# A change to a kernel

A Trainium2 kernel in Tile for eight cores. Each change is traced through the code before it is run; then its result is given, and at the end why.

## The reference

~~~python
import jax, jax.numpy as jnp
from jax import lax
import numpy as np
D_MODEL = 1024
BATCH = 1
SEQ = 512
DEPTH = 1
N_META = 16
N_HEADS = 16
HEAD_DIM = 64
D_ATTN = N_HEADS * HEAD_DIM
D_CONV = D_MODEL
CONV_WIDTH = 31
D_FF = 4 * D_MODEL
Q_BLOCK = 128
RMS_EPS = 1e-6
LN_EPS = 1e-5
PART_SIZES = [D_ATTN, D_ATTN, D_ATTN, N_HEADS, 2 * D_CONV, D_MODEL, D_MODEL]
PART_OFFSETS = [int(o) for o in np.cumsum([0] + PART_SIZES)]
N_IN = PART_OFFSETS[-1]
kernel_name = "fox_conformer_parallel_gated_hybrid"
def rms_norm(x, g):
    xf = x.astype(jnp.float32)
    y = xf * lax.rsqrt(jnp.mean(xf * xf, axis=-1, keepdims=True) + RMS_EPS)
    return (y * g.astype(jnp.float32)).astype(x.dtype)
def layer_norm(x, g, b):
    xf = x.astype(jnp.float32)
    mu = jnp.mean(xf, axis=-1, keepdims=True)
    xc = xf - mu
    var = jnp.mean(xc * xc, axis=-1, keepdims=True)
    y = xc * lax.rsqrt(var + LN_EPS) * g.astype(jnp.float32) + b.astype(jnp.float32)
    return y.astype(x.dtype)
def forgetting_attention(q, k, v, fg_logit):
    T = q.shape[1]
    scale = HEAD_DIM ** -0.5
    log_f = jax.nn.log_sigmoid(fg_logit.astype(jnp.float32))
    cum = jnp.transpose(jnp.cumsum(log_f, axis=1), (0, 2, 1))
    starts = [0] + list(range(N_META, T, Q_BLOCK))
    ends = starts[1:] + [T]
    outs = []
    for q0, q1 in zip(starts, ends):
        s = jnp.einsum('bqhd,bkhd->bhqk', q[:, q0:q1], k[:, :q1]).astype(jnp.float32) * scale
        s = s + cum[:, :, q0:q1, None] - cum[:, :, None, :q1]
        causal = jnp.arange(q0, q1)[:, None] >= jnp.arange(q1)[None, :]
        s = jnp.where(causal, s, -jnp.inf)
        p = jax.nn.softmax(s, axis=-1).astype(v.dtype)
        outs.append(jnp.einsum('bhqk,bkhd->bqhd', p, v[:, :q1]))
    return jnp.concatenate(outs, axis=1)
def causal_depthwise_conv(u, w, b):
    C = u.shape[-1]
    y = lax.conv_general_dilated(
        u, w[:, None, :].astype(u.dtype), window_strides=(1,),
        padding=((CONV_WIDTH - 1, 0),), dimension_numbers=('NWC', 'WIO', 'NWC'),
        feature_group_count=C)
    return y + b.astype(u.dtype)
def setup_float32(seed: int = 0) -> dict:
    key = jax.random.key(0)
    ks = jax.random.split(key, 20)
    nrm = lambda k, shape, fan_in: jax.random.normal(k, shape, jnp.float32) * (fan_in ** -0.5)
    gain = lambda k, shape: 1.0 + 0.02 * jax.random.normal(k, shape, jnp.float32)
    small = lambda k, shape: 0.02 * jax.random.normal(k, shape, jnp.float32)
    return {
        "x": jax.random.normal(ks[0], (BATCH, SEQ, D_MODEL), jnp.float32),
        "meta_tokens": jax.random.normal(ks[1], (N_META, D_MODEL), jnp.float32),
        "norm_mix_gain": gain(ks[2], (DEPTH, D_MODEL)),
        "w_in": nrm(ks[3], (DEPTH, D_MODEL, N_IN), D_MODEL),
        "b_forget": jax.random.uniform(ks[4], (DEPTH, N_HEADS), jnp.float32, 1.0, 6.0),
        "w_attn_out": nrm(ks[5], (DEPTH, D_ATTN, D_MODEL), D_ATTN),
        "b_glu": small(ks[6], (DEPTH, 2 * D_CONV)),
        "conv_dw_w": nrm(ks[7], (DEPTH, CONV_WIDTH, D_CONV), CONV_WIDTH),
        "conv_dw_b": small(ks[8], (DEPTH, D_CONV)),
        "conv_ln_gain": gain(ks[9], (DEPTH, D_CONV)),
        "conv_ln_bias": small(ks[10], (DEPTH, D_CONV)),
        "w_conv_out": nrm(ks[11], (DEPTH, D_CONV, D_MODEL), D_CONV),
        "b_conv_out": small(ks[12], (DEPTH, D_MODEL)),
        "w_out": nrm(ks[13], (DEPTH, D_MODEL, D_MODEL), D_MODEL),
        "norm_mlp_gain": gain(ks[14], (DEPTH, D_MODEL)),
        "w_mlp_up": nrm(ks[15], (DEPTH, D_MODEL, D_FF), D_MODEL),
        "w_mlp_down": nrm(ks[16], (DEPTH, D_FF, D_MODEL), D_FF),
        "final_norm_gain": gain(ks[17], (D_MODEL,)),
    }
def reference_float32(x, meta_tokens, norm_mix_gain, w_in, b_forget, w_attn_out, b_glu,
              conv_dw_w, conv_dw_b, conv_ln_gain, conv_ln_bias, w_conv_out, b_conv_out,
              w_out, norm_mlp_gain, w_mlp_up, w_mlp_down, final_norm_gain):
    B = x.shape[0]
    meta = jnp.broadcast_to(meta_tokens[None].astype(x.dtype), (B, N_META, D_MODEL))
    h_res = jnp.concatenate([meta, x], axis=1)
    T = h_res.shape[1]
    o = PART_OFFSETS
    for l in range(DEPTH):
        hn = rms_norm(h_res, norm_mix_gain[l])
        w_l = w_in[l]
        part = lambda i: hn @ w_l[:, o[i]:o[i + 1]]
        q = part(0).reshape(B, T, N_HEADS, HEAD_DIM)
        k = part(1).reshape(B, T, N_HEADS, HEAD_DIM)
        v = part(2).reshape(B, T, N_HEADS, HEAD_DIM)
        fg = part(3) + b_forget[l]
        glu_in = part(4) + b_glu[l]
        gate_attn = jax.nn.sigmoid(part(5))
        gate_conv = jax.nn.sigmoid(part(6))
        a = forgetting_attention(q, k, v, fg).reshape(B, T, D_ATTN) @ w_attn_out[l]
        u = glu_in[..., :D_CONV] * jax.nn.sigmoid(glu_in[..., D_CONV:])
        c = causal_depthwise_conv(u, conv_dw_w[l], conv_dw_b[l])
        c = jax.nn.silu(layer_norm(c, conv_ln_gain[l], conv_ln_bias[l]))
        c = c @ w_conv_out[l] + b_conv_out[l]
        h_res = h_res + (gate_attn * a + gate_conv * c) @ w_out[l]
        hn = rms_norm(h_res, norm_mlp_gain[l])
        h_res = h_res + jnp.square(jax.nn.relu(hn @ w_mlp_up[l])) @ w_mlp_down[l]
    y = rms_norm(h_res, final_norm_gain)
    return y[:, N_META:]
_drawn_inputs = setup_float32
def setup_float32(seed=0):
    import zlib
    import numpy as np
    out = dict(_drawn_inputs(seed))
    spreads = {}
    factors = {'norm_mix_gain': 5.721,
     'b_glu': 7.921,
     'conv_dw_b': 14.712,
     'conv_ln_gain': 27.247,
     'conv_ln_bias': 27.649,
     'b_conv_out': 19.56,
     'norm_mlp_gain': 8.851,
     'final_norm_gain': 8.203}
    for name, (base, spread) in spreads.items():
        noise = np.random.default_rng([zlib.crc32(name.encode()), seed]).standard_normal(out[name].shape)
        drawn = base * np.exp(spread * noise) if base else spread * noise
        out[name] = __import__('jax').numpy.asarray(drawn.astype(out[name].dtype))
    for name, factor in factors.items():
        out[name] = (out[name] * factor).astype(out[name].dtype)
    return out
def setup_inputs():
    return {k: jnp.asarray(v).astype(jnp.bfloat16) for k, v in setup_float32(0).items()}
def reference(**inputs):
    out = reference_float32(**{k: v.astype(jnp.float32) for k, v in inputs.items()})
    return jax.tree.map(lambda v: v.astype(jnp.bfloat16), out)
~~~

## The kernel

This version passes the check below. Parts that the changes do not touch are left out, as marked.

~~~python
import contextlib
from concourse import mybir
import concourse.bass as bass
import concourse.tile as tile
BF = mybir.dt.bfloat16
F32 = mybir.dt.float32
ACT = mybir.ActivationFunctionType
OP = mybir.AluOpType
AX = mybir.AxisListType
C8 = ("core_a", "core_b", "hbm")
G = [list(range(8))]
NEG = -1.0e30
def input_shard_spec():
    return {
        "w_mlp_up": (None, None, C8),
        "w_mlp_down": (None, C8, None),
        "conv_dw_w": (None, None, C8),
        "conv_dw_b": (None, C8),
        "b_forget": (None, C8),
    }
def kernel(tc, ins, outs):
    nc = tc.nc
    out = outs[0][0]
    P = 128
    x = ins["x"][0]
    w_in = ins["w_in"][0]
    E = mybir.EngineType
# ... lines 28 to 34 stand in the diff
            return pp.tile(shape, dt, name="ps", tag="ps")
        xt = [T([P, 1024], BF, f"xt{i}") for i in range(4)]
        xm = T([16, 1024], BF, "xm")
# ... lines 38 to 53 stand in the diff
            t = T([P, 8, n], BF, name)
            nc.sync.dma_start(out=t[:], in_=wr[:, :, bass.ds(col, n)])
            return t
        wvf = T([P, 8, 130], BF, "wvf")
        nc.sync.dma_start(out=wvf[:, :, 0:128], in_=wr[:, :, bass.ds(pid * 128 + 2048, 128)])
        nc.sync.dma_start(out=wvf[:, :, 128:130], in_=wr[:, :, bass.ds(pid * 2 + 3072, 2)])
        wgb = wload("wgb", pid * 128 + 4112)
        wga = wload("wga", pid * 128 + 3088)
        nc.sync.dma_start(out=sv2[32:34, :],
                          in_=ins["b_glu"][0].rearrange("(a c) -> a c", a=2)[:, bass.ds(pid * 128, 128)])
        wk = wload("wk", pid * 128 + 1024)
        nc.sync.dma_start(out=sv2[0:8, :], in_=rows("norm_mlp_gain"))
        nc.sync.dma_start(out=sv2[8:16, :], in_=rows("conv_ln_gain"))
        nc.sync.dma_start(out=sv2[16:24, :], in_=rows("conv_ln_bias"))
        nc.sync.dma_start(out=sv2[24:32, :], in_=rows("b_conv_out"))
        wq = wload("wq", pid * 128)
        wg = wload("wg", pid * 256 + 5136, 256)
        xo = T([64, 1024], BF, "xo")
        xv = x.rearrange("(t r q) d -> t r q d", r=8, q=16)
        for t in range(4):
            nc.sync.dma_start(out=xo[t * 16:(t + 1) * 16, :], in_=x[bass.ds(pid * 16 + t * 128, 16), :])
        class Big:
            def __init__(self, name, src, kk, n):
                self.t = T([P, kk, n], BF, name)
                v = src.rearrange("(k p) n -> p k n", p=P)
                self.todo = [(self.t[:, k, c:c + 512], v[:, k, c:c + 512]) for k in range(kk) for c in range(0, n, 512)]
            def go(self, n=99):
                for _ in range(min(n, len(self.todo))):
                    o, i_ = self.todo.pop(0)
                    nc.sync.dma_start(out=o, in_=i_)
        Wao = Big("wao", ins["w_attn_out"][0], 8, 1024)
        Wco = Big("wco", ins["w_conv_out"][0], 8, 1024)
        Wup = Big("wup", ins["w_mlp_up"][0], 8, 512)
        Wo = Big("wo", ins["w_out"][0], 8, 1024)
        Wdn = Big("wdn", ins["w_mlp_down"][0], 4, 1024)
        wao, wco, wup, wo, wdn = (b.t for b in (Wao, Wco, Wup, Wo, Wdn))
# ... lines 90 to 104 stand in the diff
            inc = cc.remote_dma_broadcast_einops(dst, src, remote_sem=sem, **kw)
            cc.wait_inc(sem, inc, acquire=[dst])
        A2A = dict(rearrange="R p S f -> S p R f")
        identf = T([P, P], F32, "identf")
        nc.gpsimd.memset(identf[:], 0.0)
        nc.gpsimd.affine_select(out=identf[:], in_=identf[:], compare_op=OP.not_equal, fill=1.0, base=0,
                                pattern=[[-1, P]], channel_multiplier=1)
        zer = T([P, 528], BF, "zer")
        nc.vector.memset(zer[:], 0.0)
        ones = T([P, P], BF, "ones")
        nc.vector.memset(ones[:], 1.0)
        onesf = T([P, P], F32, "onesf")
        nc.vector.memset(onesf[:], 1.0)
        ident = T([P, P], BF, "ident")
        nc.vector.tensor_copy(ident[:], identf[:])
        mh = T([P, 5], F32, "mh")
        nc.vector.memset(mh[:], -0.5)
        ss = T([P, 5], F32, "ss")
        nc.vector.memset(ss[:], 1.0)
        rs = T([P, 5], F32, "rs")
        junk = T([P, 1024], BF, "junk")
# ... lines 126 to 138 stand in the diff
        nc.vector.memset(prf[:, 4, :], 0.0)
        epsc = T([P, 1], F32, "epsc")
        nc.vector.memset(epsc[:], 1e-6)
        nc.scalar.activation(out=junk[:, 0:1], in_=onesf[:, 0:1], func=ACT.Sqrt)
# ... lines 143 to 164 stand in the diff
                                    base=2 - f, pattern=[[-4, 9], [1, 4]], channel_multiplier=1)
        nc.gpsimd.affine_select(out=sel[:, :, 36:37], in_=sel[:, :, 36:37], compare_op=OP.not_equal, fill=1.0,
# ... lines 167 to 179 stand in the diff
                nc.tensor.matmul(wu[:], lhsT=zer[:, 0:P], rhs=zer[:, 0:512], start=True, stop=True)
        warm(6)
        def sumsq(i, n, t, eng):
            if eng == "a":
                nc.scalar.activation(out=junk[0:n, :], in_=t[:], func=ACT.Square, accum_out=ss[0:n, i:i + 1])
            else:
                nc.vector.scalar_tensor_tensor(out=junk2[0:n, :], in0=t[:], scalar=1.0, in1=t[:], op0=OP.mult,
                                               op1=OP.mult, accum_out=ss[0:n, i:i + 1])
        hn = T([P, 8, 528], BF, "hn")
        misc = PS([P, 288], BF)
        psm = misc[:, 0:128].rearrange("p (k q) -> p k q", q=16)
        svp = misc[:, 128:136]
        wsp = PS([P, 4, 37])
        pst = [[PS([P, 4, 256], BF) for _ in range(2)] for _ in range(2)]
        def tr(i):
            for k in range(8):
                nc.tensor.transpose(pst[i // 2][k // 4][:, k % 4, (i % 2) * 128:(i % 2) * 128 + 128],
                                    xt[i][:, k * 128:(k + 1) * 128], ident[:])
# ... lines 198 to 236 stand in the diff
                                    in1=wS[:, g, 0:36].unsqueeze(2).to_broadcast([P, 36, 32]), op=OP.mult)
        nc.scalar.activation(out=rs[:], in_=ss[:], func=ACT.Sqrt, bias=epsc[:], scale=1.0 / 1024)
        nc.vector.reciprocal(rs[:], rs[:])
        nc.scalar.activation(out=junk[:, 0:1], in_=onesf[:, 0:1], func=ACT.Exp)
        for g in range(4):
            mkband(g)
        def proj(w, meta=None):
            a = PS([P, 512])
            for k in range(8):
                nc.tensor.matmul(a[:], lhsT=w[:, k], rhs=hn[:, k, 16:528], start=(k == 0), stop=(k == 7))
            if meta is not None:
                for k in range(8):
                    nc.tensor.matmul(meta, lhsT=w[:, k], rhs=hn[:, k, 0:16], start=(k == 0), stop=(k == 7))
            return a
        v1 = PS([P, 3, 130])
        v2 = PS([P, 2, 130])
        for i in range(5):
            o = v1[:, i, :] if i < 3 else v2[:, i - 3, :]
            c0 = 16 + i * 128 if i < 4 else 0
            for k in range(8):
                nc.tensor.matmul(o, lhsT=hn[:, k, c0:c0 + 128], rhs=wvf[:, k, :], start=(k == 0), stop=(k == 7))
        mt = PS([P, 6, 16])
# ... lines 259 to 270 left out
        vparts = ((v1[:], 128, 0, 3), (v2[:, 0:1, :], 128, 3, 4), (v2[0:16, 1:2, :], 16, 4, 5))
        for (src, n, i0, i1) in vparts:
# ... lines 273 to 281 left out
        nc.scalar.activation(out=junk[:, 0:1], in_=mh[:, 0:1], func=ACT.Exp)
        gm = proj(wgb, mt[:, 1, :])
        R = T([P, 528], F32, "R")
        rp = PS([P, 512])
        for i in range(5):
            n = 128 if i < 4 else 16
            o = rp[:, i * 128:(i + 1) * 128] if i < 4 else mt[:, 3, :]
            for e in range(2):
                nc.tensor.matmul(o, lhsT=ones[:], rhs=rd[:, e, i, 0:n], start=(e == 0), stop=(e == 1))
        nc.vector.tensor_copy(R[:, 16:528], rp[:])
        nc.vector.tensor_copy(R[:, 0:16], mt[:, 3, :])
        svp2 = PS([P, 34], BF)
        nc.tensor.transpose(svp2[:], sv2[:], ident[0:34, 0:34])
        svc = T([P, 34], F32, "svc")
        nc.vector.tensor_copy(svc[:], svp2[:])
        g_mlp, ln_g, ln_b, b_co = (svc[:, 8 * j:8 * j + 8] for j in range(4))
# ... lines 298 to 300 left out
        gbs = T([P, 528], F32, "gbs")
        gt = T([P, 528], F32, "gt")
        ga_s = T([P, 528], F32, "ga_s")
# ... lines 304 to 312 stand in the diff
        nc.vector.tensor_scalar(out=nlf[:, 4, :], in0=nlf[:, 4, :], scalar1=m16[:], scalar2=None, op0=OP.mult)
        nc.vector.tensor_copy(prf[:, 0, :], nlf[:, 4, :])
        for i in range(3):
            nc.vector.tensor_tensor(out=prf[:, i + 1, :], in0=prf[:, i, :], in1=nlf[:, i, :], op=OP.add)
        am = proj(wga, mt[:, 2, :])
        nc.vector.tensor_tensor(out=ga_s[:, 16:528], in0=am[:], in1=R[:, 16:528], op=OP.mult)
        nc.vector.tensor_tensor(out=ga_s[:, 0:16], in0=mt[:, 2, :], in1=R[:, 0:16], op=OP.mult)
        nc.vector.tensor_scalar(out=ga_s[:], in0=ga_s[:], scalar1=bga, scalar2=None, op0=OP.add)
        nc.vector.scalar_tensor_tensor(out=ub[:, :, 4:136].rearrange("p f m -> p m f"),
                                       in0=gt[:].rearrange("p (m f) -> p m f", f=4), scalar=1.0,
                                       in1=ga_s[:].rearrange("p (m f) -> p m f", f=4), op0=OP.add, op1=OP.mult)
# ... lines 324 to 326 left out
        Wao.go()
        Wco.go(10)
        km = proj(wk, mt[:, 0, :])
# ... lines 330 to 335 stand in the diff
        for s_ in range(3):
            for h in range(2):
                nc.vector.tensor_copy(hlp[:, :, CR[h] + s_], res[:, :, h])
            if s_ < 2:
                for h in range(2):
                    nc.vector.tensor_tensor(out=res[:, :, h], in0=res[:, :, h], in1=hlp[:, :, CR[h] + s_],
                                            op=OP.subtract)
        for h in range(2):
# ... lines 344 to 369 stand in the diff
            nc.tensor.matmul(r1[:, i * 128:(i + 1) * 128], lhsT=hlp[:, i, :], rhs=ident[:], start=True, stop=True)
        nc.tensor.matmul(r2[:], lhsT=hlp[:, 4, :], rhs=ident[:, 0:16], start=True, stop=True)
        for h in range(2):
# ... lines 373 to 381 stand in the diff
                    nc.tensor.matmul(cv[:, g % 2, :], lhsT=band[:, g, dl * 4:dl * 4 + 4, :].rearrange("p f c -> p (f c)"),
                                     rhs=U[:, g, dl:dl + 128], start=(dl == 0), stop=(dl == 8))
            for g in (2 * gp, 2 * gp + 1):
# ... lines 385 to 453 stand in the diff
                                    in1=rc[:, h, :].unsqueeze(2).to_broadcast([P, 4, 64]), op=OP.mult)
        def bc(a):
# ... lines 456 to 463 stand in the diff
        mu = T([P, 64], F32, "mu")
        nc.vector.tensor_scalar(out=mu[:], in0=mus[:], scalar1=1.0 / 1024, scalar2=None, op0=OP.mult)
        xc = T([P, 8, 64], F32, "xc")
        nc.vector.tensor_tensor(out=xc[:].rearrange("p r (w f) -> p r f w", f=4),
# ... lines 468 to 507 stand in the diff
            nc.scalar.activation(out=th[:, ks], in_=xg[:, ks], func=ACT.Tanh, scale=0.5)
        for hf in range(2):
            ks = slice(hf * 4, hf * 4 + 4)
            nc.vector.scalar_tensor_tensor(out=cs[:, ks], in0=th[:, ks], scalar=1.0, in1=xg[:, ks], op0=OP.add,
                                           op1=OP.mult)
        nc.sync.dma_start(out=hold[:], in_=aA[0:1, 0, 0:16])
        Wo.go()
        Wup.go()
        Wdn.go()
        nc.sync.dma_start(out=fgt[:], in_=ins["final_norm_gain"].rearrange("(k o f) -> k o f", k=8, o=1)
                          .to_broadcast([8, 16, P]))
        for k in range(8):
            nc.scalar.activation(out=wup[:, k, :], in_=wup[:, k, :], func=ACT.Copy, scale=g_mlp[:, k:k + 1])
        az = T([P, 8, 64], F32, "az")
        zz = T([P, 8, 64], BF, "zz")
        cz = T([P, 8, 64], F32, "cz")
        def own(w, src, mm0):
            o = PS([P, 4, 64])
            for m in range(4):
                for k in range(8):
                    nc.tensor.matmul(o[:, m, :], lhsT=w[:, k, (mm0 + m) * 128:(mm0 + m + 1) * 128], rhs=src[:, k, :],
                                     start=(k == 0), stop=(k == 7))
            return o
        nc.scalar.activation(out=junk[:, 0:1], in_=ss[:, 0:1], func=ACT.Sqrt)
# ... lines 532 to 544 stand in the diff
        for hf, co in enumerate(cos):
            ms = slice(hf * 4, hf * 4 + 4)
            nc.vector.tensor_tensor(out=gc2[:, ms, :], in0=gc2[:, ms, :], in1=co[:], op=OP.mult)
            nc.vector.tensor_tensor(out=zz[:, ms, :], in0=cz[:, ms, :], in1=gc2[:, ms, :], op=OP.add)
        ho = PS([P, 8, 64])
        for hf in range(2):
            for m in range(8):
                for k in range(hf * 4, hf * 4 + 4):
                    nc.tensor.matmul(ho[:, m, :], lhsT=wo[:, k, m * 128:(m + 1) * 128], rhs=zz[:, k, :],
                                     start=(k == 0 and m == 0), stop=(k == 7), skip_group_check=True)
        warm(6)
        hb = [T([P, 8, 16], BF, f"hb{t}") for t in range(4)]
        hk = [T([P, 8, 16], F32, f"hk{t}") for t in range(4)]
        for dst in (hb, hk):
            for t in range(4):
                ts_ = slice(t * 16, t * 16 + 16)
                nc.vector.scalar_tensor_tensor(out=dst[t][:], in0=ho[:, :, ts_], scalar=0.5, in1=xoT[:, :, ts_],
# ... lines 562 to 569 stand in the diff
            nc.gpsimd.tensor_copy(selt[:, d, d * 16:(d + 1) * 16], id16[:])
        bsel = T([P, P], F32, "bsel")
        nc.vector.tensor_copy(bsel[:].rearrange("p (d q) -> p d q", q=16), id16[:].unsqueeze(1).to_broadcast([P, 8, 16]))
# ... lines 573 to 576 left out
        def up(t):
            u = PS([P, 4, P])
# ... lines 579 to 585 left out
        def down(t):
            part = T([P, 1024], BF, f"part{t}")
            cuts = (0, 512, 1024) if t < 3 else (0, 512, 768, 1024)
            for n_, (c0, c1) in enumerate(zip(cuts, cuts[1:])):
                y = PS([P, 512])
                for m in range(4):
                    nc.tensor.matmul(y[:, 0:c1 - c0], lhsT=ff[t][:, m, :], rhs=wdn[:, m, c0:c1], start=(m == 0),
                                     stop=(m == 3))
                if n_ % 2 == 0:
                    nc.vector.tensor_copy(part[:, c0:c1], y[:, 0:c1 - c0])
                else:
                    nc.scalar.copy(part[:, c0:c1], y[:, 0:c1 - c0])
            send(rec[t][:], part[:], rearrange="R (S q) d -> S (R q) d")
# ... lines 599 to 606 stand in the diff
        hQ = T([P, 4, P], F32, "hQ")
        def hstat2():
            msp = PS([P, 4])
            nc.tensor.matmul(msp[:], lhsT=bsel[:], rhs=hs_[:], start=True, stop=True)
            ms = T([P, 4], F32, "ms")
            nc.vector.tensor_scalar(out=ms[:], in0=msp[:], scalar1=1.0 / 1024, scalar2=1e-6, op0=OP.mult, op1=OP.add)
            nc.vector.reciprocal(r2_[:], ms[:])
            nc.vector.tensor_tensor(out=hQ[:], in0=hN[:], in1=ms[:].unsqueeze(2).to_broadcast([P, 4, P]), op=OP.mult)
        yf = [T([P, P], F32, f"yf{t}") for t in range(4)]
        fr = [T([P, 1], F32, f"fr{t}") for t in range(4)]
        def fin1(t):
            fin = PS([P, P])
            nc.tensor.matmul(fin[:], lhsT=identf[:], rhs=hQ[:, t, :], start=True, stop=False)
            for d in range(8):
                nc.tensor.matmul(fin[:], lhsT=selt[:, d, :], rhs=rec[t][:, d * 128:(d + 1) * 128], start=False,
                                 stop=(d == 7))
            fs = T([P, 1], F32, f"fs{t}")
            nc.scalar.activation(out=junk[:, 0:P], in_=fin[:], func=ACT.Square, scale=r2_[:, t:t + 1], accum_out=fs[:])
# ... lines 625 to 654 left out
~~~

## The check

Each version is built for the chip and then run in the instruction-level simulator with its race detector on. The run must end, and the outputs must be finite and agree with the reference within bounds. A version can fail by a data race, a semaphore race, a deadlock, NaN or inf, wrong values, a read of memory that it has not written, or a refusal by the build. The simulator fills memory that was never written with NaN and refuses most reads of bytes that still belong to an earlier tile. Tile gives a tile its slot at its first write; tiles of one tag take their slots in the order in which the code first writes them, while other ready work may be reordered; a deadlock over slots is found when the kernel is built.

## Change 1, to the kernel above

~~~diff
--- before.py
+++ after.py
@@ -28,7 +28,8 @@
     with tc.sbuf_pool(name="sb", bufs=1) as sb, tc.psum_pool(name="ps", bufs=8) as pp, \
             tc.manual_schedule(engines={E.PE, E.DVE, E.Activation, E.Pool}), contextlib.ExitStack() as stack:
         SHARE = {"part0": "xt0", "part1": "xt1", "part2": "xt2", "part3": "xt3", "az": "wk", "cz": "wq", "hN": "wgb",
-                 "hT": "wga", "selt": "xm", "xg": "gbs", "xc": "ga_s", "th": "gt", "hQ": "wvf", "gc2": "ggs0"}
+                 "hT": "wga", "selt": "xm", "xg": "gbs", "xc": "ga_s", "th": "gt", "hQ": "wvf", "gc2": "ggs0",
+                 "PTa0": "xt0", "PTa1": "xt1", "PTb0": "xt2", "PTb1": "xt3"}
         def T(shape, dt, name):
             return sb.tile(shape, dt, name=name, tag=SHARE.get(name, name))
         def PS(shape, dt=F32):
@@ -38,16 +39,15 @@
         sv = T([8, P], BF, "sv")
         sv2 = T([34, P], BF, "sv2")
         dwr = T([32, P], BF, "dwr")
-        for i in range(4):
+        for i in range(2):
             nc.sync.dma_start(out=xt[i][:], in_=x[i * 128:(i + 1) * 128, :])
         def rows(name):
             return ins[name][0].rearrange("(k p) -> k p", p=P)
         nc.scalar.dma_start(out=sv[:], in_=rows("norm_mix_gain"))
+        for i in range(2, 4):
+            nc.scalar.dma_start(out=xt[i][:], in_=x[i * 128:(i + 1) * 128, :])
         nc.scalar.dma_start(out=xm[:], in_=ins["meta_tokens"][:, :])
         bfg = T([P, 2], BF, "bfg")
-        nc.scalar.dma_start(out=bfg[:], in_=ins["b_forget"][0:1, :].to_broadcast([P, 2]))
-        nc.scalar.dma_start(out=dwr[0:31, :], in_=ins["conv_dw_w"][0])
-        nc.scalar.dma_start(out=dwr[31:32, :], in_=ins["conv_dw_b"][:, :])
         pid = nc.sync.partition_id()
         wr = w_in.rearrange("(k p) n -> p k n", p=P)
         def wload(name, col, n=128):
@@ -90,15 +90,14 @@
         Wao.go(12)
         fgt = T([P, P], BF, "fgt")
         cA = T([P, 8, 64], BF, "cA")
-        gA = T([P, 16, 64], BF, "gA")
+        gA = [T([P, 8, 64], BF, f"gA{n}") for n in range(2)]
         aA = T([P, 8, 64], BF, "aA")
         HN = [T([P, 8, 8, 16], BF, f"HN{t}") for t in range(4)]
         rec = [T([P, 1024], BF, f"rec{t}") for t in range(4)]
         Y = [T([P, 8, P], BF, f"Y{t}") for t in range(4)]
         HNd = [h[:].rearrange("p r k q -> p r (k q)") for h in HN]
-        gAd = gA[:].rearrange("p (s a) f -> p s (a f)", a=2)
-        cc = stack.enter_context(tc.collective(replica_groups=G, sems=15, shared_outs=[
-            cA[:], gAd, aA[:]] + HNd + [r[:] for r in rec] + [y[:] for y in Y]))
+        cc = stack.enter_context(tc.collective(replica_groups=G, sems=16, shared_outs=[
+            cA[:], gA[0][:], gA[1][:], aA[:]] + HNd + [r[:] for r in rec] + [y[:] for y in Y]))
         sems = iter(cc.sems)
         def send(dst, src, **kw):
             sem = next(sems)
@@ -126,13 +125,8 @@
         junk2 = T([P, 1024], BF, "junk2")
         ub = T([P, 4, 136], BF, "ub")
         nc.vector.memset(ub[:, :, 0:4], 0.0)
-        vb = T([P, 5, 2, 128], BF, "vb")
-        nc.vector.memset(vb[:, 4], 0.0)
-        nc.vector.memset(vb[:, 0:4, :, 64:66], 1.0)
-        nc.vector.memset(vb[0:16, 4, :, 64:66], 1.0)
-        pt4 = [T([P, 512], BF, f"pt{h}4") for h in range(2)]
-        for t in pt4:
-            nc.vector.memset(t[:], 0.0)
+        vb = T([P, 4, 2, 66], BF, "vb")
+        nc.vector.memset(vb[:, :, :, 64:66], 1.0)
         z = T([P, 5, 2], F32, "z")
         nc.vector.memset(z[:], 0.0)
         prf = T([P, 5, 2], F32, "prf")
@@ -143,22 +137,21 @@
         kz = T([P, 2, 528], BF, "kz")
         qz = T([P, 2, 512], BF, "qz")
         CR = (64, 0)
-        MR = (96, 32)
         trif = T([P, P], F32, "trif")
         nc.gpsimd.affine_select(out=trif[:], in_=onesf[:], compare_op=OP.is_ge, fill=0.0, base=0,
                                 pattern=[[1, P]], channel_multiplier=-1)
         maskn = T([P, P], BF, "maskn")
         nc.gpsimd.affine_select(out=maskn[:], in_=zer[:, 0:P], compare_op=OP.is_ge, fill=NEG, base=0,
                                 pattern=[[-1, P]], channel_multiplier=1)
-        maskt = T([P, P], BF, "maskt")
-        nc.gpsimd.affine_select(out=maskt[:], in_=zer[:, 0:P], compare_op=OP.is_ge, fill=NEG, base=0,
-                                pattern=[[1, P]], channel_multiplier=-1)
         i32 = T([P, 32], BF, "i32")
         nc.vector.tensor_copy(i32[0:32, :], identf[0:32, 0:32])
         nc.vector.tensor_copy(i32[32:64, :], identf[32:64, 32:64])
         nc.vector.tensor_copy(i32[64:96, :], identf[64:96, 64:96])
         nc.vector.tensor_copy(i32[96:128, :], identf[96:128, 96:128])
         sel = T([32, 4, 37], BF, "sel")
+        nc.gpsimd.dma_start(out=dwr[0:31, :], in_=ins["conv_dw_w"][0])
+        nc.gpsimd.dma_start(out=dwr[31:32, :], in_=ins["conv_dw_b"][:, :])
+        nc.gpsimd.dma_start(out=bfg[:], in_=ins["b_forget"][0:1, :].to_broadcast([P, 2]))
         nc.gpsimd.memset(sel[:], 0.0)
         for f in range(4):
             nc.gpsimd.affine_select(out=sel[0:31, f, 0:36], in_=sel[0:31, f, 0:36], compare_op=OP.not_equal, fill=0.5,
@@ -167,13 +160,21 @@
                                 base=-31, pattern=[[0, 4], [0, 1]], channel_multiplier=1)
         nc.gpsimd.memset(kz[:], 0.0)
         nc.gpsimd.memset(qz[:], 0.0)
+        for h in range(2):
+            nc.gpsimd.memset(qz[CR[h]:CR[h] + 3, h, :], 1.0)
         hlp = T([P, 5, P], BF, "hlp")
         nc.gpsimd.memset(hlp[:], 0.0)
-        nmp = T([P, 4, P], BF, "nmp")
-        nc.gpsimd.memset(nmp[:], 0.0)
         m16 = T([P, 1], F32, "m16")
         nc.vector.memset(m16[:], 0.0)
         nc.vector.memset(m16[0:16, :], 1.0)
+        id16 = T([P, 16], F32, "id16")
+        nc.vector.reduce_sum(id16[:], identf[:].rearrange("p (r q) -> p q r", q=16), axis=AX.X)
+        id8 = T([P, 8], F32, "id8")
+        nc.vector.reduce_sum(id8[:], identf[:].rearrange("p (r q) -> p r q", q=16), axis=AX.X)
+        repl = T([P, 8, 16], BF, "repl")
+        nc.vector.tensor_copy(repl[:], ident[:, 0:16].unsqueeze(1).to_broadcast([P, 8, 16]))
+        vbm = T([P, 8, 66], BF, "vbm")
+        nc.vector.tensor_copy(vbm[:, :, 64:66], id8[:].unsqueeze(2).to_broadcast([P, 8, 2]))
         def warm(n):
             wu = PS([P, 512])
             for _ in range(n):
@@ -198,39 +199,35 @@
         def evac(a):
             for k in range(8):
                 o, i_ = hn[:, k, 16 + a * 256:272 + a * 256], pst[a][k // 4][:, k % 4, :]
-                if k < 4:
+                if k < 5:
                     nc.vector.tensor_scalar(out=o, in0=i_, scalar1=g_mix[:, k:k + 1], scalar2=None, op0=OP.mult)
                 else:
                     nc.scalar.activation(out=o, in_=i_, func=ACT.Copy, scale=g_mix[:, k:k + 1])
-        tr(0)
         nc.tensor.transpose(svp, sv[:], ident[0:8, 0:8])
-        sumsq(0, 128, xt[0], "d")
         g_mix = T([P, 8], F32, "g_mix")
         nc.vector.tensor_copy(g_mix[:], svp)
+        tr(0)
+        sumsq(0, 128, xt[0], "d")
         tr(1)
-        sumsq(1, 128, xt[1], "a")
         evac(0)
+        tr(2)
+        for k in range(8):
+            nc.tensor.transpose(psm[:, k, :], xm[:, k * 128:(k + 1) * 128], ident[0:16, 0:16])
+        tr(3)
         for f in range(4):
             for g in range(4):
                 nc.tensor.matmul(wsp[f * 32:(f + 1) * 32, g, :], lhsT=dwr[:].rearrange("j (c g) -> j g c", g=4)[:, g, :],
                                  rhs=sel[:, f, :], start=True, stop=True, tile_position=(0, f * 32))
-        wS = T([P, 4, 37], F32, "wS")
-        nc.vector.tensor_copy(wS[:], wsp[:])
-        for k in range(8):
-            nc.tensor.transpose(psm[:, k, :], xm[:, k * 128:(k + 1) * 128], ident[0:16, 0:16])
-        tr(2)
-        warm(1)
-        tr(3)
         warm(4)
-        sumsq(2, 128, xt[2], "d")
         evac(1)
         nc.vector.tensor_tensor(out=hn[:, :, 0:16], in0=psm, in1=g_mix[:].unsqueeze(2).to_broadcast([P, 8, 16]),
                                 op=OP.mult)
+        wS = T([P, 4, 37], F32, "wS")
+        nc.vector.tensor_copy(wS[:], wsp[:])
+        sumsq(1, 128, xt[1], "d")
+        sumsq(2, 128, xt[2], "a")
         sumsq(3, 128, xt[3], "a")
         sumsq(4, 16, xm, "d")
-        def rpow(o, i, s1, s2):
-            nc.vector.tensor_scalar(out=o, in0=i, scalar1=s1, scalar2=s2, op0=OP.mult, op1=OP.add)
-            nc.gpsimd.tensor_tensor(out=o, in0=o, in1=mh[0:o.shape[0], 0:o.shape[1]], op=OP.pow)
         band = T([P, 4, 36, 32], BF, "band")
         def mkband(g):
             nc.gpsimd.tensor_tensor(out=band[:, g], in0=i32[:].unsqueeze(1).to_broadcast([P, 36, 32]),
@@ -304,9 +301,12 @@
         nc.vector.tensor_tensor(out=gbs[:, 16:528], in0=gm[:], in1=R[:, 16:528], op=OP.mult)
         nc.vector.tensor_tensor(out=gbs[:, 0:16], in0=mt[:, 1, :], in1=R[:, 0:16], op=OP.mult)
         nc.scalar.activation(out=gt[:], in_=gbs[:], func=ACT.Tanh, bias=bgb2[:], scale=0.5)
-        for h in range(2):
-            nc.scalar.activation(out=qz[CR[h]:CR[h] + 3, h, :], in_=zer[CR[h]:CR[h] + 3, 0:512], func=ACT.Copy, bias=1.0)
-            nc.scalar.activation(out=kz[MR[h]:MR[h] + 1, h, :], in_=zer[MR[h]:MR[h] + 1, :], func=ACT.Copy, bias=1.0)
+        for i in range(4):
+            src = v1[:, i, 0:128] if i < 3 else v2[:, 0, 0:128]
+            nc.scalar.activation(out=vb[:, i, :, 0:64], in_=src.rearrange("p (h d) -> p h d", h=2), func=ACT.Copy,
+                                 scale=rs[:, i:i + 1])
+        vmb = T([P, 128], BF, "vmb")
+        nc.scalar.activation(out=vmb[:], in_=v2[:, 1, 0:128], func=ACT.Copy, scale=rs[:, 4:5])
         nlf = T([P, 5, 2], F32, "nlf")
         nc.vector.scalar_tensor_tensor(out=nlf[:], in0=z[:], scalar=0.0, in1=e1[:], op0=OP.min, op1=OP.subtract)
         nc.vector.tensor_scalar(out=nlf[:], in0=nlf[:], scalar1=-1.0, scalar2=None, op0=OP.mult)
@@ -330,6 +330,14 @@
         ncp = PS([P, 5, 2])
         nc.tensor.matmul(ncp[:], lhsT=trif[:], rhs=nlf[:], start=True, stop=False)
         nc.tensor.matmul(ncp[:], lhsT=onesf[:], rhs=prf[:], start=False, stop=True)
+        vmp = PS([P, P])
+        nc.tensor.matmul(vmp[:], lhsT=repl[:].rearrange("p u m -> p (u m)"), rhs=vmb[:], start=True, stop=True)
+        vm = T([P, 128], F32, "vm")
+        nc.scalar.copy(vm[:], vmp[:])
+        nc.gpsimd.tensor_tensor(out=vbm[:].rearrange("p (h i) d -> p h i d", h=2)[:, :, :, 0:64],
+                                in0=vm[:].rearrange("p (h d) -> p h d", h=2).unsqueeze(2).to_broadcast([P, 2, 4, 64]),
+                                in1=id8[:].rearrange("p (h i) -> p h i", h=2).unsqueeze(3).to_broadcast([P, 2, 4, 64]),
+                                op=OP.mult)
         qm = proj(wq)
         res = T([P, 5, 2], F32, "res")
         nc.vector.tensor_copy(res[:], ncp[:])
@@ -344,26 +352,19 @@
             hs = slice(h * 64, h * 64 + 64)
             nc.vector.tensor_tensor(out=kz[hs, h, 16:528], in0=km[hs, :], in1=R[hs, 16:528], op=OP.mult)
             nc.vector.tensor_tensor(out=kz[hs, h, 0:16], in0=mt[hs, 0, :], in1=R[hs, 0:16], op=OP.mult)
-        for h in range(2):
-            hs = slice(h * 64, h * 64 + 64)
             nc.vector.scalar_tensor_tensor(out=qz[hs, h, :], in0=qm[hs, :], scalar=0.125, in1=R[hs, 16:528],
                                            op0=OP.mult, op1=OP.mult)
-        for (src, n, i0, i1) in vparts:
-            nc.vector.tensor_tensor(out=vb[0:n, i0:i1, :, 0:64],
-                                    in0=src[:, :, 0:128].rearrange("p i (h d) -> p i h d", h=2),
-                                    in1=rs[0:n, i0:i1].unsqueeze(2).unsqueeze(3).to_broadcast([n, i1 - i0, 2, 64]),
-                                    op=OP.mult)
         def perm(ap):
             return ap.rearrange("p (t r q) -> p t r q", r=8, q=16)
         def perm_out(ap):
             return ap.rearrange("p r (t q) -> p t r q", q=16)
-        gg = T([P, 8, 2, 64], BF, "gg")
+        gg = [T([P, 8, 64], BF, f"gg{n}") for n in range(2)]
         ggs = [T([P, 512], F32, f"ggs{n}") for n in range(2)]
         def gate(n_):
             g = proj(wg[:, :, n_ * 128:(n_ + 1) * 128])
             nc.vector.tensor_tensor(out=ggs[n_][:], in0=g[:], in1=R[:, 16:528], op=OP.mult)
-            nc.scalar.activation(out=gg[:, :, n_, :].rearrange("p r (t q) -> p t r q", q=16), in_=perm(ggs[n_][:]),
-                                 func=ACT.Tanh, scale=0.5)
+            nc.scalar.activation(out=perm_out(gg[n_][:]), in_=perm(ggs[n_][:]), func=ACT.Tanh, scale=0.5)
+            send(gA[n_][:], gg[n_][:], **A2A)
         r1 = PS([P, 512])
         r2 = PS([P, 16])
         for i in range(4):
@@ -373,9 +374,9 @@
             rr = slice(CR[h], CR[h] + 3)
             nc.scalar.copy(kz[rr, h, 16:528], r1[rr, :])
             nc.scalar.copy(kz[rr, h, 0:16], r2[rr, :])
-        gate(0)
         cvs = T([P, 4, 8, 16], BF, "cvs")
-        for gp in range(2):
+        cft = T([P, 4, 8, 16], BF, "cft")
+        def conv(gp):
             cv = PS([P, 2, P])
             for g in (2 * gp, 2 * gp + 1):
                 for dl in range(9):
@@ -385,69 +386,50 @@
                 nc.scalar.activation(out=cvs[:, g].rearrange("p r (t m) -> p t r m", m=4),
                                      in_=cv[:, g % 2, :].rearrange("p (t r m) -> p t r m", r=8, m=4), func=ACT.Identity,
                                      bias=wS[:, g, 36:37])
-        cft = T([P, 4, 8, 16], BF, "cft")
-        for f in range(4):
-            (nc.sync if f < 2 else nc.gpsimd).dma_start(out=cft[:, f], in_=cvs[f * 32:(f + 1) * 32].rearrange("c g r w -> c g (r w)"))
-        Wco.go()
-        mx = T([P, 8], F32, "mx")
-        mmx = T([P, 8], F32, "mmx")
-        sm = PS([P, 8, 16])
-        nm = T([P, 8], F32, "nm")
-        for h in range(2):
-            for i in range(4):
-                n = (i + 1) * 128
-                c = h * 4 + i
-                q = qz[:, h, i * 128:(i + 1) * 128]
+        nmx = T([P, 2, 5], F32, "nmx")
+        pq = T([P, 8, 528], BF, "pq")
+        pm = T([P, 8, 16], BF, "pm")
+        PTa = [T([P, 1024], BF, f"PTa{h}") for h in range(2)]
+        PTb = [T([P, 512], BF, f"PTb{h}") for h in range(2)]
+        def scores(h, i):
+            q = qz[:, h, i * 128:(i + 1) * 128]
+            n = 144 + i * 128
+            cuts = ((0, n),) if i < 3 else ((0, 272), (272, 528))
+            ss_ = []
+            for (a, b) in cuts:
                 s = PS([P, 512])
-                nc.tensor.matmul(s[:, 0:n], lhsT=q, rhs=kz[:, h, 16:16 + n], start=True, stop=False)
-                nc.tensor.matmul(s[:, n - 128:n], lhsT=ident[:], rhs=maskn[:], start=False, stop=True)
-                nc.tensor.matmul(sm[:, c, :], lhsT=q, rhs=kz[:, h, 0:16], start=True, stop=True)
-                nc.vector.reduce_max(mx[:, c:c + 1], s[:, 0:n], axis=AX.X)
-        nc.vector.reduce_max(mmx[:], sm[:], axis=AX.X)
-        nc.vector.tensor_tensor(out=nm[:], in0=mx[:], in1=mmx[:], op=OP.max)
-        for h in range(2):
-            nc.vector.tensor_scalar(out=nmp[:, :, MR[h]], in0=nm[:, h * 4:h * 4 + 4], scalar1=-1.0, scalar2=None,
-                                    op0=OP.mult)
-        g1 = proj(wg[:, :, 128:256])
-        mrs = [PS([P, 512]) for _ in range(2)]
-        for m_ in mrs:
-            for i in range(4):
-                nc.tensor.matmul(m_[:, i * 128:(i + 1) * 128], lhsT=nmp[:, i, :], rhs=ident[:], start=True, stop=True)
-        nc.scalar.copy(qz[96:97, 0, :], mrs[0][96:97, :])
-        nc.vector.tensor_copy(qz[32:33, 1, :], mrs[1][32:33, :])
-        nc.vector.tensor_tensor(out=ggs[1][:], in0=g1[:], in1=R[:, 16:528], op=OP.mult)
-        cT = T([P, 8, 4, 16], BF, "cT")
-        nc.scalar.copy(cT[:].rearrange("p r f w -> p f r w"), cft[:])
-        send(cA[:], cT[:].rearrange("p r f w -> p r (f w)"), **A2A)
-        hold = T([1, 16], BF, "hold")
-        nc.sync.dma_start(out=hold[:], in_=cT[0:1, 0, 0, :])
-        Wo.go(12)
-        xop = PS([P, 8, 64], BF)
-        for k in range(8):
-            nc.tensor.transpose(xop[:, k, :], xo[:, k * 128:(k + 1) * 128], ident[0:64, 0:64])
-        pts = [[], []]
-        def st(h, js):
-            for j in js:
-                kk, c0, q0 = (128, 16 + j * 128, j * 128) if j < 4 else (16, 0, 0)
-                n = 512 - q0
-                s = PS([P, 512])
-                nc.tensor.matmul(s[:, 0:n], lhsT=kz[:, h, c0:c0 + 128], rhs=qz[:, h, q0:512], start=True,
-                                 stop=(j == 4))
-                if j < 4:
-                    nc.tensor.matmul(s[:, 0:128], lhsT=ident[:], rhs=maskt[:], start=False, stop=True)
-                t = T([P, n], BF, f"pt{h}{j}") if j < 4 else pt4[h]
-                nc.scalar.activation(out=t[0:kk, :], in_=s[0:kk, 0:n], func=ACT.Exp)
-                pts[h].append((j, kk, q0, t))
+                last = b == n
+                nc.tensor.matmul(s[:, 0:b - a], lhsT=q, rhs=kz[:, h, a:b], start=True, stop=not last)
+                if last:
+                    nc.tensor.matmul(s[:, b - a - 128:b - a], lhsT=ident[:], rhs=maskn[:], start=False, stop=True)
+                ss_.append((s, a, b))
+            for n_, (s, a, b) in enumerate(ss_):
+                c = i + n_
+                nc.vector.tensor_reduce(out=nmx[:, h, c:c + 1], in_=s[:, 0:b - a], axis=AX.X, op=OP.max, negate=True)
+            if i == 3:
+                nc.vector.tensor_tensor(out=nmx[:, h, 3:4], in0=nmx[:, h, 3:4], in1=nmx[:, h, 4:5], op=OP.min)
+            if h == 1 and i == 0:
+                nc.scalar.activation(out=pm[:, 4, :], in_=s[:, 0:16], func=ACT.Exp, bias=nmx[:, h, i:i + 1])
+            for (s, a, b) in ss_:
+                nc.scalar.activation(out=pq[:, h * 4 + i, a:b], in_=s[:, 0:b - a], func=ACT.Exp, bias=nmx[:, h, i:i + 1])
+        def tposed(h, i, j):
+            return PTa[h][:, (512 if i == 2 else 0) + j * 128:][:, 0:128] if i > 1 else \
+                PTb[h][:, (256 if i == 0 else 0) + j * 128:][:, 0:128]
+        def tpos(h, i, tp, off):
+            for j in range(i + 1):
+                nc.tensor.transpose(tp[:, off + j * 128:off + (j + 1) * 128], pq[:, h * 4 + i, 16 + j * 128:144 + j * 128],
+                                    ident[:])
         an = T([P, 4, P], BF, "an")
         rc = T([P, 2, 4], F32, "rc")
-        def pv(h):
-            o = PS([P, 4, 66])
+        ptm = T([P, P], BF, "ptm")
+        def pv(h, o, i):
+            for j in range(i + 1):
+                nc.tensor.matmul(o[:, i, :], lhsT=tposed(h, i, j), rhs=vb[:, j, h, :], start=(i == 3 and j == 0),
+                                 stop=False, skip_group_check=True)
+        def pvm(h, o):
             for i in range(4):
-                use = [e for e in pts[h] if e[0] == 4 or e[0] <= i]
-                for n_, (j, kk, q0, t) in enumerate(use):
-                    nc.tensor.matmul(o[:, i, :], lhsT=t[:, i * 128 - q0:i * 128 - q0 + 128], rhs=vb[:, j, h, 0:66],
-                                     start=(n_ == 0), stop=(n_ == len(use) - 1))
-            return o
+                nc.tensor.matmul(o[:, i, :], lhsT=ptm[:], rhs=vbm[:, h * 4 + i, :], start=False, stop=(i == 3),
+                                 skip_group_check=True)
         def pvn(h, o):
             nc.vector.reciprocal(rc[:, h, :], o[:, :, 64])
             nc.vector.tensor_tensor(out=an[:, :, h * 64:(h + 1) * 64], in0=o[:, :, 0:64],
@@ -456,8 +438,57 @@
             return a.unsqueeze(1).to_broadcast([P, 8, 64])
         def bcf(a):
             return a.unsqueeze(2).to_broadcast([P, 8, 64])
-        st(0, (4, 0, 1, 2, 3))
-        st(1, (4, 0))
+        for i in (3, 2, 1, 0):
+            scores(0, i)
+        nc.gpsimd.tensor_copy(pm[:, 0:4, :], pq[:, 0:4, 0:16])
+        conv(0)
+        for i in (3, 2, 1, 0):
+            scores(1, i)
+            if i == 1:
+                nc.gpsimd.tensor_copy(pm[:, 5:8, :], pq[:, 5:8, 0:16])
+        conv(1)
+        for f in range(4):
+            (nc.sync if f < 2 else nc.gpsimd).dma_start(out=cft[:, f], in_=cvs[f * 32:(f + 1) * 32].rearrange("c g r w -> c g (r w)"))
+        Wco.go()
+        os_ = [PS([P, 4, 66]) for _ in range(2)]
+        for h in range(2):
+            ta = PS([P, 1024], BF)
+            tpos(h, 3, ta, 0)
+            nc.vector.tensor_copy(PTa[h][:, 0:512], ta[:, 0:512])
+            tpos(h, 2, ta, 512)
+            nc.scalar.copy(PTa[h][:, 512:896], ta[:, 512:896])
+            tb = PS([P, 1024], BF)
+            tpos(h, 1, tb, 0)
+            tpos(h, 0, tb, 256)
+            if h == 1:
+                nc.tensor.transpose(tb[:, 512:640], pm[:].rearrange("p u m -> p (u m)"), ident[:])
+            nc.vector.tensor_copy(PTb[h][:, 0:384], tb[:, 0:384])
+            if h == 1:
+                nc.scalar.copy(ptm[:], tb[:, 512:640])
+            for i in (3, 2, 1, 0):
+                pv(h, os_[h], i)
+        for h in range(2):
+            pvm(h, os_[h])
+        cT = T([P, 8, 4, 16], BF, "cT")
+        nc.vector.tensor_copy(cT[:].rearrange("p r f w -> p f r w"), cft[:])
+        send(cA[:], cT[:].rearrange("p r f w -> p r (f w)"), **A2A)
+        hold = T([1, 16], BF, "hold")
+        nc.sync.dma_start(out=hold[:], in_=cT[0:1, 0, 0, :])
+        Wo.go(12)
+        for h in range(2):
+            pvn(h, os_[h])
+        atp = PS([P, 512], BF)
+        for i in range(4):
+            nc.tensor.transpose(atp[:, i * 128:(i + 1) * 128], an[:, i, :], ident[:])
+        aT = T([P, 8, 64], BF, "aT")
+        nc.vector.tensor_copy(perm_out(aT[:]), perm(atp[:]))
+        send(aA[:], aT[:], **A2A)
+        gate(0)
+        xop = PS([P, 8, 64], BF)
+        for k in range(8):
+            nc.tensor.transpose(xop[:, k, :], xo[:, k * 128:(k + 1) * 128], ident[0:64, 0:64])
+        xoT = T([P, 8, 64], F32, "xoT")
+        nc.scalar.copy(xoT[:], xop[:])
         mus = PS([P, 64])
         for k in range(8):
             nc.tensor.matmul(mus[:], lhsT=ones[:], rhs=cA[:, k, :], start=(k == 0), stop=(k == 7))
@@ -468,40 +499,22 @@
                                 in0=cA[:].rearrange("p r (f w) -> p r f w", f=4),
                                 in1=mu[:].rearrange("p (f w) -> p f w", f=4).unsqueeze(1).to_broadcast([P, 8, 4, 16]),
                                 op=OP.subtract)
-        st(1, (1, 2, 3))
-        nc.scalar.activation(out=gg[:, :, 1, :].rearrange("p r (t q) -> p t r q", q=16), in_=perm(ggs[1][:]),
-                             func=ACT.Tanh, scale=0.5)
-        xoT = T([P, 8, 64], F32, "xoT")
-        nc.scalar.copy(xoT[:], xop[:])
-        o0 = pv(0)
         sq = T([P, 8, 64], BF, "sq")
-        nc.vector.tensor_tensor(out=sq[:], in0=xc[:], in1=xc[:], op=OP.mult)
+        nc.scalar.activation(out=sq[:], in_=xc[:], func=ACT.Square)
         xg = T([P, 8, 64], F32, "xg")
-        nc.gpsimd.tensor_tensor(out=xg[:], in0=xc[:], in1=bcf(ln_g), op=OP.mult)
-        pvn(0, o0)
-        o1 = pv(1)
-        pvn(1, o1)
-        vs = PS([64, 1])
+        nc.vector.tensor_tensor(out=xg[:], in0=xc[:], in1=bcf(ln_g), op=OP.mult)
+        rvb = PS([P, 64])
         for k in range(8):
-            nc.tensor.matmul(vs[:], lhsT=sq[:, k, :], rhs=ones[:, 0:1], start=(k == 0), stop=(k == 7))
-        rv = T([64, 1], F32, "rv")
-        rpow(rv[:], vs[:], 1.0 / 1024, 1e-5)
-        atp = PS([P, 512], BF)
-        for i in range(4):
-            nc.tensor.transpose(atp[:, i * 128:(i + 1) * 128], an[:, i, :], ident[:])
-        aT = T([P, 8, 64], BF, "aT")
-        nc.vector.tensor_copy(perm_out(aT[:]), perm(atp[:]))
-        send(aA[:], aT[:], **A2A)
-        rvd = T([64, 64], F32, "rvd")
-        nc.vector.tensor_scalar(out=rvd[:], in0=identf[0:64, 0:64], scalar1=rv[:], scalar2=None, op0=OP.mult)
-        rvb = PS([P, 64])
-        nc.tensor.matmul(rvb[:], lhsT=onesf[0:64, :], rhs=rvd[:], start=True, stop=True)
-        send(gAd, gg[:].rearrange("p s a f -> p s (a f)"), **A2A)
+            nc.tensor.matmul(rvb[:], lhsT=ones[:], rhs=sq[:, k, :], start=(k == 0), stop=(k == 7))
+        rv = T([P, 64], F32, "rv")
+        nc.vector.tensor_scalar(out=rv[:], in0=rvb[:], scalar1=1.0 / 1024, scalar2=1e-5, op0=OP.mult, op1=OP.add)
+        nc.gpsimd.tensor_tensor(out=rv[:], in0=rv[:], in1=mh[:, 0:1].to_broadcast([P, 64]), op=OP.pow)
+        gate(1)
         th = T([P, 8, 64], F32, "th")
         cs = T([P, 8, 64], BF, "cs")
         for hf in range(2):
             ks = slice(hf * 4, hf * 4 + 4)
-            nc.vector.tensor_tensor(out=xg[:, ks], in0=xg[:, ks], in1=rvb[:].unsqueeze(1).to_broadcast([P, 4, 64]),
+            nc.vector.tensor_tensor(out=xg[:, ks], in0=xg[:, ks], in1=rv[:].unsqueeze(1).to_broadcast([P, 4, 64]),
                                     op=OP.mult)
             nc.vector.tensor_tensor(out=xg[:, ks], in0=xg[:, ks], in1=ln_b[:, ks].unsqueeze(2).to_broadcast([P, 4, 64]),
                                     op=OP.add)
@@ -532,13 +545,13 @@
         warm(6)
         aos = [own(wao, aA, hf * 4) for hf in range(2)]
         gc2 = T([P, 8, 64], F32, "gc2")
-        nc.vector.tensor_scalar(out=gc2[:], in0=gA[:, 8:16, :], scalar1=1.0, scalar2=0.5, op0=OP.add, op1=OP.mult)
+        nc.vector.tensor_scalar(out=gc2[:], in0=gA[1][:], scalar1=1.0, scalar2=0.5, op0=OP.add, op1=OP.mult)
         b2 = T([P, 8], F32, "b2")
         nc.vector.tensor_scalar(out=b2[:], in0=b_co, scalar1=2.0, scalar2=None, op0=OP.mult)
         nc.vector.tensor_tensor(out=cz[:], in0=gc2[:], in1=bcf(b2[:]), op=OP.mult)
         for hf, ao in enumerate(aos):
             ms = slice(hf * 4, hf * 4 + 4)
-            nc.vector.scalar_tensor_tensor(out=az[:, ms, :], in0=gA[:, ms, :], scalar=1.0, in1=ao[:], op0=OP.add,
+            nc.vector.scalar_tensor_tensor(out=az[:, ms, :], in0=gA[0][:, ms, :], scalar=1.0, in1=ao[:], op0=OP.add,
                                            op1=OP.mult)
             nc.vector.tensor_tensor(out=cz[:, ms, :], in0=cz[:, ms, :], in1=az[:, ms, :], op=OP.add)
         cos = [own(wco, cs, hf * 4) for hf in range(2)]
@@ -562,8 +575,6 @@
                                                op0=OP.mult, op1=OP.add)
                 if dst is hb:
                     send(HNd[t], hb[t][:].rearrange("p k q -> p (k q)"), repeat="R p f -> S p R f")
-        id16 = T([P, 16], F32, "id16")
-        nc.vector.reduce_sum(id16[:], identf[:].rearrange("p (r q) -> p q r", q=16), axis=AX.X)
         selt = T([P, 8, P], BF, "selt")
         nc.gpsimd.memset(selt[:], 0.0)
         for d in range(8):
@@ -599,8 +610,7 @@
         def hstat1():
             hp = PS([P, 4, P])
             for t in range(4):
-                nc.tensor.matmul(hp[:, t, :], lhsT=hk[t][:].rearrange("p k q -> p (k q)"), rhs=identf[:], start=True,
-                                 stop=True)
+                nc.tensor.transpose(hp[:, t, :], hk[t][:].rearrange("p k q -> p (k q)"), identf[:])
             nc.vector.tensor_copy(hN[:], hp[:])
             for t in range(4):
                 nc.scalar.activation(out=junk[:, 0:P], in_=hN[:, t, :], func=ACT.Square, accum_out=hs_[:, t:t + 1])
~~~

### Trace

1. Hunks, in order.
 - SHARE gains PTa0, PTa1, PTb0, PTb1 on tags xt0 to xt3.
 - xt2 and xt3 load on the scalar queue; dwr and bfg load on the gpsimd queue.
 - gA becomes two tiles; sems goes from 15 to 16.
 - vb shrinks to [P,4,2,66]; pt4, maskt, nmp and MR go.
 - qz gets memset ones at CR rows; id16 moves up; id8, repl and vbm are new.
 - The opening transposes, evac and sumsq are reordered; rpow goes.
 - vb is filled by ScalarE; vmb, vmp, vm and the vbm product are new.
 - gg splits in two; gate now sends.
 - Attention becomes row-wise: scores, pq, pm, PE transposes into PTa/PTb, pv, pvm.
 - The layer norm rv becomes [P,64]; gA[0]/gA[1] are read; hstat1 uses transposes.

2. Tags. On xt0 the write order is xt0, PTa0, part0. xt0 is last read by `tr(0)` and `sumsq(0, ...)`, both before `PTa[h][:, 0:512]` is written; PTa0 is last read by pv, before down(0) writes part0. PTa is 1024 bf16 = 2048 B, equal to xt; PTb at 512 fits. No cycle.

3. Semaphores. Sends: cA, gA[0], gA[1], aA make 4; HNd 4, rec 4 and Y 4 (of which the Y sends lie in omitted lines) give 16. `sems=16` agrees, and shared_outs lists both gA halves.

4. dwr and bfg on gpsimd. dwr's rows 0-30 and row 31 are both written before the wsp matmuls in program order, and the dependency is tracked by Tile. The DMAs are plain bf16 copies, no cast needed on the evidence. Closed.

5. The added VectorE constants. `nc.vector.reduce_sum(id16[:], identf[:].rearrange("p (r q) -> p q r", q=16), axis=AX.X)`: 128 columns split into r=8, q=16; the view is [128,16,8]; reducing the innermost axis r leaves 16 values per partition, and id16 is [P,16]. id16[p,q] = 1 where p mod 16 = q. Agrees.
 Next: `id8 = T([P, 8], F32, "id8")` then `nc.vector.reduce_sum(id8[:], identf[:].rearrange("p (r q) -> p q r", q=16), axis=AX.X)`. The view is the same [128,16,8], with q=16 fixed and r=8 derived. Reducing r again leaves 16 results per partition, while the output names 8. Could X mean the middle axis? The id16 line uses the same view and axis and takes 16, so X is the innermost axis; the two lines cannot both have a matching output.

6. What should id8 hold? `vbm[:, :, 64:66]` takes id8 broadcast over 8 units, and the gpsimd product uses `id8[:].rearrange("p (h i) -> p h i", h=2)`, so id8[p,u] must be 1 where p // 16 = u. That needs the view "p r q" ([128,8,16], q reduced to 8 values). The line has the other order. If only the first 8 of the 16 results landed, id8[p,u] would be 1 where p mod 16 = u: a different matrix, so partition 0 would still match unit 0 but partition 17 would select unit 1 while partition 1 would also select it, mixing units of ptm. So even without a refusal the meta tokens' share would be wrong. The Trainium skill's page on VectorE scalar operands and write accounting says destination writes are counted exactly, a program writing more elements than the destination pattern promises hanging; a 16-against-8 reduce is therefore not an operand pair that any layer can execute correctly. The instruction's shapes are static, so the mismatch is visible when it is built.

7. qz ones. `nc.gpsimd.memset(qz[CR[h]:CR[h] + 3, h, :], 1.0)` hits rows 64-66 for h=0 and 0-2 for h=1, after the memset of zero. The later qz writes touch rows 0-63 for h=0 and 64-127 for h=1: disjoint. The two Pool memsets overlap on partitions served by the same cores, and Tile orders them. Closed.

8. Scores. For i=3, n=528, cuts (0,272),(272,528); nmx columns 3 and 4, combined by min after negation. For i=0, n=144, mask on the last 128 columns. nmx columns: i=2 writes column 2 alone. For h=1, i=0, `pm[:, 4, :]` gets 16 columns directly; 5 to 7 come from pq, 0 to 3 from h=0: all eight units written before the pm transpose. Each s is at most 400 fp32, within a bank.

9. Transposes. PTa: i=3 at 0-511, i=2 at 512-895; PTb: i=1 at 0-255, i=0 at 256-383; tposed reads exactly these. ta as 1024 bf16 is 2048 B, one bank. Output dtype matches input bf16.

10. pv accumulation. The first matmul (i=3, j=0) has start, clearing the bank's bits; groups i=2,1,0 then overwrite first and add after, on disjoint 66-column ranges (264 fp32 in all). This is the idiom the Trainium skill's PSUM page describes: `first_mm` only on the first matmul in the bank. pvm then adds. Sound.

11. Meta values. vmb is [P,128] from v2[:,1], all 128 rows projected from hn columns 0-127; repl has zeros in rows 16 and up, so vmp[u*16+m] is meta row m. vm goes to SBUF before the gpsimd product, which has no PSUM operand.

12. Layer norm. rvb sums sq over partitions with a full ones matrix, giving [P,64]; rv is in SBUF before the Pool pow. hstat1's fp32 transpose writes fp32 PSUM: legal.

13. Weighing. The ring, tag, score and accumulation changes close. The id8 line remains: 16 reduced values into an 8-wide output, certain on every schedule and earliest, since it is met as the kernel is traced. The expected first failure is a shape refusal by the build; a hang or wrong meta terms would follow only if that were let through.

Verdict before the run: the build refuses it (chance of passing: 4 in 100).

### Result

The version gave wrong values.

~~~text
AssertionError: relative error 9.116828e-01 > 2e-2
assert 0.9116828188506365 < 0.02
~~~

## Trying a fix

The message gives only a relative error, 0.912 against the limit 0.02. Columns 5136-6159 are `gate_attn`, 6160-7183 `gate_conv`. `wload("wg", pid * 256 + 5136, 256)` gives core s tiles 2s and 2s+1 of the sixteen. Formerly `gAd` placed them at `gA[:, 2s+a]`, so `gA[:, 0:8]` and `gA[:, 8:16]` were the two gates. The change sends half n to `gA[n][:, s]`: even tiles then act as attention gates, odd ones as convolution gates. The repair can make core s load tiles s and 8+s; doing it at the load keeps both sends and all readers. Steps 5 and 6 misquote the `id8` line: the diff has `"p (r q) -> p r q"`, which leaves eight values with one at p // 16, so it needs no repair.

~~~diff
--- before.py
+++ after.py
@@ -68,5 +68,7 @@
         nc.sync.dma_start(out=sv2[24:32, :], in_=rows("b_conv_out"))
         wq = wload("wq", pid * 128)
-        wg = wload("wg", pid * 256 + 5136, 256)
+        wg = T([P, 8, 256], BF, "wg")
+        nc.sync.dma_start(out=wg[:, :, 0:128], in_=wr[:, :, bass.ds(pid * 128 + 5136, 128)])
+        nc.sync.dma_start(out=wg[:, :, 128:256], in_=wr[:, :, bass.ds(pid * 128 + 6160, 128)])
         xo = T([64, 1024], BF, "xo")
         xv = x.rearrange("(t r q) d -> t r q d", r=8, q=16)
~~~

Core s now sends attention tile s in `gA[0]` and convolution tile s in `gA[1]`, the order that `az` and `gc2` read. The size of `wg` is unchanged, and its largest column is 7183, inside `w_in`. One more DMA is issued, in the form already used for `wvf`. A further value fault could remain in the rewritten attention, but its offsets, masks and sums agree when recounted. Chance of passing: 92 in 100.

The patched version passed the check.

The run bears out the load as the fault: with tiles s and 8+s loaded, the check passes, though the patched version was not run on a chip. The patch cures the fault and keeps the split `gA` and both sends; it gives up only the single 256-column load, now two. The pass also fits the `id8` line as printed, which the patch left alone. Loading tiles s and 8+s was one repair and not the only one: readers that took the even tiles from `gA[0]` and the odd ones from `gA[1]` would also have matched the old load. No other printed place needs the same mending.

## Why change 1 failed

The deciding rule comes from the code: an exchange must deliver the gate block that its reader expects, and the A2A destination slot is the sender. Before change 1 the view `"p (s a) f -> p s (a f)"` with `a=2` put the two adjacent tiles that core s loads at blocks 2s and 2s+1 of one `gA`, so the sixteen blocks stood in column order. Without it, only slot 0 of `gA[0]` and slot 7 of `gA[1]` were right; 14 of 16 blocks were misplaced. A chip would compute the same wrong gates, since the indices are plain arithmetic.

The trace in hindsight. Steps 5, 6 and 13 went wrong over a line that is sound. Step 5 misquoted it with id16's pattern and took its view for [128,16,8]. The view printed in change 1 is [128,8,16], and reducing q gives exactly what step 6 asked for; the patched version keeps the line.

Step 3 is where the cause passed by: it counted sends and listed both `gA` halves, but did not ask which gate's blocks each half carried. Setting the unchanged `pid * 256 + 5136` beside the removed `a=2` view and the new readers `gA[0][:, ms, :]` and `gA[1][:]`, for core 1, shows block 2 landing in slot 1 of `gA[0]`, where block 1 is read, and block 3 in slot 1 of `gA[1]`, where block 9 is read.

Step 7's "same cores" is also false for h=0: the memset starting at partition 64 counts its cores from there, so core 0 serves rows 64 to 66, which core 4 served in the full memset. The order there rests on Tile's dependency alone.

To carry over. When an exchanged buffer is split, or the view that placed its blocks is removed, follow the block one core loads, by its global column, through the sender slot to the reader, for core 1 as well as core 0. Work out the output axes of each quoted rearrange from its own pattern before resting a finding on its axis order; two lines that look alike may differ there.
